# A change to a kernel

A Trainium2 kernel in Tile for eight cores. Each change is traced through the code before it is run; then its result is given, and at the end why.

## The inputs

From the reference program:

~~~python
D_MODEL = 1024
BATCH = 1
SEQ = 1024
DEPTH = 1
MEM_LEN = 256
LN_EPS = 1e-5
DN_ALPHA = (2.0 * DEPTH) ** 0.25
DN_BETA = (8.0 * DEPTH) ** -0.25
DIL_GROUPS = ((128, 1), (512, 4), (2048, 16))
N_DIL_GROUPS = 3
DIL_HEADS = 4
DIL_HEAD_DIM = 128
DIL_WIDTH = DIL_HEADS * DIL_HEAD_DIM
DIL_GROUP_COLS = N_DIL_GROUPS * DIL_HEADS * DIL_HEAD_DIM
DIL_QKV_COLS = 3 * DIL_GROUP_COLS
DIL_BLOCK = 128
REL_BUCKETS = 32
REL_MAX_DIST = 2048
HG_HEADS = 4
HG_DK = 128
HG_DV = 128
HG_WIDTH = HG_HEADS * HG_DV
HG_COLS = 4 * HG_WIDTH
HG_I_OFF = DIL_QKV_COLS + HG_WIDTH
HG_CHUNK = 64
MEM_HEADS = 4
MEM_HEAD_DIM = 128
MEM_WIDTH = MEM_HEADS * MEM_HEAD_DIM
N_BRANCHES = 3
GATE_COLS = N_BRANCHES * D_MODEL
IN_COLS = DIL_QKV_COLS + HG_COLS + MEM_WIDTH + GATE_COLS
IN_SPLITS = (DIL_QKV_COLS, DIL_QKV_COLS + HG_COLS, DIL_QKV_COLS + HG_COLS + MEM_WIDTH)
PEER_HEADS = 8
PEER_N_KEYS = 128
PEER_N_EXPERTS = PEER_N_KEYS * PEER_N_KEYS
PEER_DHALF = 128
PEER_DKEY = 2 * PEER_DHALF
def setup_float32(seed: int = 0) -> dict:
    key = jax.random.key(0)
    ks = jax.random.split(key, 18)
    f32 = jnp.float32
    def nrm(k, shape, scale):
        return jax.random.normal(k, shape, f32) * scale
    col_scale = np.ones((IN_COLS,), np.float32)
    col_scale[2 * DIL_GROUP_COLS:3 * DIL_GROUP_COLS] = DN_BETA
    col_scale[HG_I_OFF:HG_I_OFF + HG_WIDTH] = DN_BETA
    mem_scale = np.concatenate([np.ones((MEM_WIDTH,)), np.full((MEM_WIDTH,), DN_BETA)]).astype(np.float32)
    d_inv = D_MODEL ** -0.5
    return {
        'x': nrm(ks[0], (BATCH, SEQ, D_MODEL), 1.0),
        'mem': nrm(ks[1], (BATCH, MEM_LEN, D_MODEL), 1.0),
        'w_in': nrm(ks[2], (DEPTH, D_MODEL, IN_COLS), d_inv) * jnp.asarray(col_scale),
        'b_gate': nrm(ks[3], (DEPTH, GATE_COLS), 0.1),
        'w_mem_kv': nrm(ks[4], (DEPTH, D_MODEL, 2 * MEM_WIDTH), d_inv) * jnp.asarray(mem_scale),
        'rel_bias': nrm(ks[5], (REL_BUCKETS, N_DIL_GROUPS * DIL_HEADS), 0.3),
        'hgrn_lb': nrm(ks[6], (DEPTH + 1, HG_HEADS * HG_DK), 0.1),
        'hgrn_norm_w': 1.0 + nrm(ks[7], (DEPTH, HG_WIDTH), 0.05),
        'w_branch': nrm(ks[8], (DEPTH, N_BRANCHES, DIL_WIDTH, D_MODEL), DIL_WIDTH ** -0.5 * DN_BETA),
        'w_out': nrm(ks[9], (DEPTH, D_MODEL, D_MODEL), d_inv * DN_BETA),
        'ln1_g': 1.0 + nrm(ks[10], (DEPTH, D_MODEL), 0.05),
        'ln1_b': nrm(ks[11], (DEPTH, D_MODEL), 0.02),
        'w_peer_q': nrm(ks[12], (DEPTH, D_MODEL, PEER_HEADS * PEER_DKEY), d_inv),
        'peer_sub_keys': nrm(ks[13], (DEPTH, PEER_HEADS, 2, PEER_N_KEYS, PEER_DHALF), PEER_DHALF ** -0.5),
        'peer_u': nrm(ks[14], (DEPTH, PEER_N_EXPERTS, D_MODEL), d_inv),
        'peer_v': nrm(ks[15], (DEPTH, PEER_N_EXPERTS, D_MODEL), DN_BETA),
        'ln2_g': 1.0 + nrm(ks[16], (DEPTH, D_MODEL), 0.05),
        'ln2_b': nrm(ks[17], (DEPTH, D_MODEL), 0.02),
    }
def setup_float32(seed=0):
    import zlib
    import numpy as np
    out = dict(_drawn_inputs(seed))
    spreads = {}
    factors = {'b_gate': 3.343, 'rel_bias': 3.58, 'hgrn_norm_w': 3.003, 'ln2_b': 2.881}
    for name, (base, spread) in spreads.items():
        noise = np.random.default_rng([zlib.crc32(name.encode()), seed]).standard_normal(out[name].shape)
        drawn = base * np.exp(spread * noise) if base else spread * noise
        out[name] = __import__('jax').numpy.asarray(drawn.astype(out[name].dtype))
    for name, factor in factors.items():
        out[name] = (out[name] * factor).astype(out[name].dtype)
    return out
def setup_inputs():
    return {k: jnp.asarray(v).astype(jnp.bfloat16) for k, v in setup_float32(0).items()}
~~~

## The kernel

This version passes the check below. Parts that the changes do not touch are left out, as marked.

~~~python
import math
from contextlib import ExitStack
import numpy as np
import ml_dtypes
# ... lines 5 to 10 stand in the diff
F32 = mybir.dt.float32
I32 = mybir.dt.int32
X = mybir.AxisListType.X
ds = bass.ds
ALL = [list(range(8))]
ALPHA = 2.0 ** 0.25
EPS = 1e-5
NEG = -1e30
SCALE = 128 ** -0.5
# ... lines 20 to 41 left out
def _consts():
    p = np.arange(128)
    ident = np.eye(128)
    flip = np.eye(128)[::-1]
    hmask = (p[:, None] // 64 == p[None, :] // 64) & (p[None, :] >= p[:, None])
    iota = np.broadcast_to(p[None, :], (128, 128))
    ones = np.full((128, 128), 1.0 / 128)
    return np.concatenate([ident, flip, hmask, iota, ones], 1).astype(ml_dtypes.bfloat16)
def kernel(tc, ins, outs):
# ... lines 51 to 58 stand in the diff
    flag_d = nc.inline_tensor(np.repeat(np.array([[0.0], [1.0]], np.float32), 128, 1), name="halfflag")
    sel6_d = nc.inline_tensor(np.repeat(np.eye(6), 128, 1).astype(ml_dtypes.bfloat16), name="sel6")
    code = np.concatenate([np.arange(128), [16 * a + b for a in range(4) for b in range(16)], [16 * a + b for a in range(4, 16) for b in range(4)]])
    codes_d = nc.inline_tensor(code.astype(np.int32)[None], name="codes")
    neg_d = nc.inline_tensor(np.full((1, 3456), NEG).astype(ml_dtypes.bfloat16), name="negrow")
    wv_d = nc.dram_tensor("wvec_scratch", [2, 9 * 384], BF)
# ... lines 65 to 71 stand in the diff
        ident, flip, hmaskc, iota, ones = (cst[:, i * 128:(i + 1) * 128] for i in range(5))
        mhalf = P0.tile([128, 1], F32, name="mhalf")
        V.memset(mhalf[:], -0.5)
        epst = P0.tile([128, 1], F32, name="epst")
        V.memset(epst[:], EPS)
        codes = P0.tile([128, 240], I32, name="codes")
# ... lines 78 to 81 left out
        def layer_norm(pool, t, gi, out, r=slice(0, 128), act=False):
            st = pool.tile([128, 2, 6], F32, name="ln_st")
            mv = pool.tile([128, 2], F32, name="ln_mv")
            rs = pool.tile([128, 1], F32, name="ln_rs")
            for i in range(2):
                V.bn_stats(out=st[r, i], in_=t[r, i * 512:(i + 1) * 512])
            V.bn_aggr(out=mv[r], in_=st[r].rearrange("p a b -> p (a b)"))
            if act:
                S.activation(rs[r], mv[r, 1:2], AF.Sqrt, bias=epst[r])
                V.reciprocal(rs[r], rs[r])
            else:
                G.tensor_scalar(rs[r], mv[r, 1:2], EPS, None, op0=A.add)
                G.tensor_tensor(rs[r], rs[r], mhalf[r], op=A.pow)
            V.scalar_tensor_tensor(t[r], t[r], mv[r, 0:1], gi[r, 0], op0=A.subtract, op1=A.mult)
            V.scalar_tensor_tensor(out[r], t[r], rs[r], gi[r, 1], op0=A.mult, op1=A.add)
        def load_ln(n):
            lnp = P0.tile([128, 2, 1024], BF, name="lnp")
            for i in range(2):
                SY.dma_start(out=lnp[:, i], in_=ins[n + ("_g", "_b")[i]][0].partition_broadcast(128))
            return lnp
        val = P0.tile([128, 8, 2, 16], F32, name="val")
        PM = ExitStack()
        pm = PM.enter_context(tc.sbuf_pool(name="PM", bufs=1))
        gates = pm.tile([128, 3072], BF, name="gates", tag="gates")
        bg = pm.tile([6, 512], BF, name="bg")
        sel6 = pm.tile([6, 6, 128], BF, name="sel6")
        xtown = pm.tile([128, 8, 128], BF, name="xtown")
        R1 = pm.tile([128, 8, 384], BF, name="R1")
        P1 = ExitStack()
        p1 = P1.enter_context(tc.sbuf_pool(name="P1", bufs=1, side="right"))
        st = P1.enter_context(tc.sbuf_pool(name="ST", bufs=2, side="right"))
        PS = ExitStack()
        pp = PS.enter_context(tc.psum_pool(name="pp", bufs=2))
        pt = PS.enter_context(tc.psum_pool(name="pt", bufs=1))
# ... lines 116 to 128 stand in the diff
            return WG[g][:, :, i]
        def load_w(n):
            src, col = blocks[n][2:]
# ... lines 132 to 138 stand in the diff
        SY.dma_start(out=cst[:], in_=consts_d[:, :])
        onehot = p1.tile([33, 9 * 384], BF, name="onehot", tag="S1")
        relc = p1.tile([33, 3], BF, name="relc")
        V.memset(relc[:], NEG)
        G.dma_start(out=relc[0:32, :], in_=ins["rel_bias"].rearrange("r (g h) -> r g h", h=4)[:, :, ds(head, 1)].squeeze(2))
        flag = p1.tile([128, 1], F32, name="flag")
        G.dma_start(out=flag[:], in_=flag_d[ds(j, 1), :].rearrange("o p -> p o"))
        lbt = p1.tile([128, 2], BF, name="lbt")
        G.dma_start(out=lbt[:], in_=ins["hgrn_lb"][:, ds(head * 128, 128)].rearrange("l p -> p l"))
        nw = p1.tile([128, 1], BF, name="nw")
        G.dma_start(out=nw[:], in_=ins["hgrn_norm_w"][:, ds(head * 128, 128)].rearrange("l p -> p l"))
        G.dma_start(out=wv_d[0:1, :], in_=neg_d[:, :])
        ntp = [0]
        def transpose8(dst, src, evac):
            pool, name = ((pt, "tp"), (po, "o"), (pf, "f"))[ntp[0] % 3]
            ntp[0] += 1
# ... lines 155 to 177 stand in the diff
            T.matmul(ps[:, i:i + 1], onehot[:, i * 128:(i + 1) * 128], relc[:, g:g + 1], start=True, stop=True)
        wcol = p1.tile([128, 27], BF, name="wcol")
        V.tensor_copy(wcol[:], ps[:, 0:27])
        tp = pl.tile([128, 8, 128], BF, name="tpw", tag="L")
        T.transpose(tp[0:27, 0], wcol[:], ident)
        wrow = p1.tile([27, 128], BF, name="wrow")
        V.tensor_copy(wrow[:], tp[0:27, 0])
        G.dma_start(out=wv_d[1, :].rearrange("(a c) -> a c", c=128), in_=wrow[:])
        BT = p1.tile([128, 9, 256], BF, name="BT")
        wvA = bass.AP(tensor=wv_d[:, :].tensor, offset=0, ap=[[9 * 384, 2], [1, 128], [384, 9], [1, 128]])
        wvB = bass.AP(tensor=wv_d[:, :].tensor, offset=9 * 384 + 128, ap=[[1, 128], [384, 9], [1, 128]])
        G.dma_start(out=BT[:, :, 0:128], in_=wvA[ds(j, 1)].squeeze(0))
        G.dma_start(out=BT[:, :, 128:256], in_=wvB)
        ms_tiles = []
        for a in range(2):
# ... lines 193 to 238 stand in the diff
        VM = p1.tile([128, 2, 128], BF, name="VM")
        ps = pp.tile([128, 512], F32, name="acc")
        for k in range(8):
            T.matmul(ps[:, 0:256], wb("mk")[:, k], mT[:, k], start=(k == 0), stop=(k == 7))
        V.tensor_copy(KM[:], ps[:, 0:256])
        for a in range(2):
            ps = pp.tile([128, 512], F32, name="acc")
# ... lines 246 to 252 stand in the diff
            ps = pp.tile([128, 512], F32, name="acc")
            T.matmul(ps[:], sel6[:, c], bg[:], start=True, stop=False)
            for k in range(8):
                T.matmul(ps[:], xtown[:, k], wgt[:, k], start=False, stop=(k == 7))
            S.activation(gates[:, c * 512:(c + 1) * 512], ps[:], AF.Tanh, scale=0.5)
        def filler8(dst, src, evac):
            tp = pf.tile([128, 8, 128], BF, name="f")
            for k in range(8):
                T.transpose(tp[:, k], src[:, k * 128:(k + 1) * 128], ident)
            evac(dst, tp[:])
        uT = [P0.tile([128, 8, 512], BF, name=f"uT{i}", tag=f"W{i}") for i in range(4)]
        def load_u(e):
# ... lines 265 to 281 stand in the diff
            Pm = st.tile([128, 1408], BF, name="Pm")
            V.tensor_reduce(nm[:, 0:1], LA[:], axis=X, op=A.max)
            V.tensor_reduce(nm[:, 1:2], LB[:], axis=X, op=A.max)
            V.tensor_reduce(nm[:, 2:3], LC[:, 0:128], axis=X, op=A.max)
            V.tensor_reduce(nm[:, 3:4], nm[:, 0:3], axis=X, op=A.max, negate=True)
            V.tensor_reduce(nm[:, 4:5], LC[:, 128:384], axis=X, op=A.max, negate=True)
            S.activation(Pm[:, 0:512], LA[:], AF.Exp, bias=nm[:, 3:4], accum_out=zs[:, 0:1])
            S.activation(Pm[:, 512:1024], LB[:], AF.Exp, bias=nm[:, 3:4], accum_out=zs[:, 1:2])
            S.activation(Pm[:, 1024:1152], LC[:, 0:128], AF.Exp, bias=nm[:, 3:4], accum_out=zs[:, 2:3])
            S.activation(Pm[:, 1152:1408], LC[:, 128:384], AF.Exp, bias=nm[:, 4:5], accum_out=zs[:, 4:5])
            V.tensor_reduce(zs[:, 3:4], zs[:, 0:3], axis=X, op=A.add)
            V.reciprocal(zs[:, 3:5], zs[:, 3:5])
            V.tensor_scalar(Pm[:, 0:1152], Pm[:, 0:1152], zs[:, 3:4], None, op0=A.mult)
            V.tensor_scalar(Pm[:, 1152:1408], Pm[:, 1152:1408], zs[:, 4:5], None, op0=A.mult)
            PT = st.tile([128, 11, 128], BF, name="PT", bufs=1)
            for c0, n in ((0, 8), (8, 3)):
                tp = pt.tile([128, 8, 128], BF, name="tp")
                for c in range(n):
# ... lines 300 to 370 stand in the diff
            load_u(e)
        attention(1)
        for e in range(5, 8):
# ... lines 374 to 383 stand in the diff
        qe = p1.tile([128, 512], BF, name="qe")
        ke = p1.tile([128, 512], BF, name="ke")
        qa = p1.tile([128, 512], BF, name="qa")
        kl = p1.tile([128, 512], BF, name="kl")
# ... lines 388 to 399 stand in the diff
        e4 = p1.tile([128, 8, 64], F32, name="e4", tag="ht", bufs=3)
        S.activation(e4[:], aB[:], AF.Exp)
        V.tensor_tensor(qa[:], flat(e4[:]), qn[:], op=A.mult)
# ... lines 403 to 421 stand in the diff
            T.matmul(ps[:, ks], ke[:, ks], qe[:, ks], start=True, stop=True)
        V.copy_predicated(scm[:], hm[:].unsqueeze(1).to_broadcast([128, 4, 128]), ps[:].rearrange("p (a c) -> p a c", a=4))
# ... lines 424 to 430 stand in the diff
                if n < 7:
                    new = p1.tile([128, 128], F32, name="state", bufs=3)
                    V.scalar_tensor_tensor(new[:], state[:], dec[:, n:n + 1], up[:, c * 128:(c + 1) * 128], op0=A.mult, op1=A.add)
                    state = new
        attention(3)
        for e in range(12, 16):
            load_u(e)
        for hh in range(2):
            kt_ = st.tile([128, 1024], BF, name="kst", tag="xs", bufs=4)
            SY.dma_start(out=kt_[:].rearrange("p (a d) -> p a d", a=8), in_=ins["peer_sub_keys"][0].rearrange("h p n d -> n (h p) d")[:, hh * 8:(hh + 1) * 8])
            filler8(keysT[:, hh * 8:(hh + 1) * 8], kt_, V.tensor_copy)
        oT = pp.tile([128, 512], F32, name="acc")
        for kt in range(4):
            ks = slice(kt * 128, (kt + 1) * 128)
            T.matmul(oT[:, ks], iB[:, kt], scm[:, kt], start=True, stop=False)
            for c in range(2):
                n = 2 * kt + c
                T.matmul(oT[:, n * 64:(n + 1) * 64], sbf[:, n], qa[:, n * 64:(n + 1) * 64], start=False, stop=(c == 1))
        sq = p1.tile([128, 512], BF, name="sq", tag="klA")
        S.activation(sq[:], oT[:], AF.Square)
        ps = pp.tile([128, 512], F32, name="acc")
        T.matmul(ps[:], ones, sq[:], start=True, stop=True)
        rs = p1.tile([128, 512], F32, name="rs", tag="ht", bufs=3)
        S.activation(rs[:], ps[:], AF.Ln, bias=epst[:])
        S.activation(rs[:], rs[:], AF.Exp, scale=-0.5)
        gs = p1.tile([128, 512], F32, name="gs", tag="ht", bufs=3)
# ... lines 457 to 467 stand in the diff
        wout = [chunk([128, 8, 512], ins["w_out"][0].rearrange("(k p) d -> p k d", p=128)[:, :, dh * 512:(dh + 1) * 512]) for dh in range(2)]
# ... lines 469 to 475 stand in the diff
        for dh in range(2):
            sl = slice(dh * 512, (dh + 1) * 512)
            m0, m1 = mt[:, 2 * dh], mt[:, 2 * dh + 1]
            for g in range(3):
                ps = pp.tile([128, 512], F32, name="acc")
                for h in range(4):
                    T.matmul(ps[:], R1s[:, h, g], wbr[g][:, h, sl], start=(h == 0), stop=(h == 3))
                V.scalar_tensor_tensor(m0 if g == 0 else m1, gates[:, g * 1024 + dh * 512:g * 1024 + (dh + 1) * 512], 1.0, ps[:], op0=A.add, op1=A.mult)
                if g == 1:
                    V.tensor_tensor(m0, m0, m1, op=A.add)
                if g == 2:
                    V.tensor_tensor(mg[:, sl], m0, m1, op=A.add)
            tp = pt.tile([128, 8, 128], BF, name="tp")
            for k in range(4):
                T.transpose(tp[:, k], mg[:, (dh * 4 + k) * 128:(dh * 4 + k + 1) * 128], ident)
            S.mul(mgT[:, dh * 4:dh * 4 + 4], tp[:, 0:4], 0.5)
        res = pm.tile([128, 1024], F32, name="res", tag="mt")
        lst = pm.tile([128, 2, 6], F32, name="lst")
        mv = pm.tile([128, 2], F32, name="mv")
        rs1 = pm.tile([128, 1], F32, name="rs1")
        for dh in range(2):
            sl = slice(dh * 512, (dh + 1) * 512)
            ps = pp.tile([128, 512], F32, name="acc")
            for k in range(8):
                T.matmul(ps[:], mgT[:, k], wout[dh][:, k], start=(k == 0), stop=(k == 7))
            V.scalar_tensor_tensor(res[:, sl], xown[:, sl], ALPHA, ps[:], op0=A.mult, op1=A.add)
            V.bn_stats(out=lst[:, dh], in_=res[:, sl])
        V.bn_aggr(out=mv[:], in_=lst[:].rearrange("p a b -> p (a b)"))
        G.tensor_scalar(rs1[:], mv[:, 1:2], EPS, None, op0=A.add)
        G.tensor_tensor(rs1[:], rs1[:], mhalf[:], op=A.pow)
        hbf = pm.tile([128, 1024], BF, name="hbf", tag="mg")
        halves = [slice(dh * 512, (dh + 1) * 512) for dh in range(2)]
        for sl in halves:
            V.scalar_tensor_tensor(res[:, sl], res[:, sl], mv[:, 0:1], ln1[:, 0, sl], op0=A.subtract, op1=A.mult)
        for dh, sl in enumerate(halves):
            V.scalar_tensor_tensor(hbf[:, sl], res[:, sl], rs1[:], ln1[:, 1, sl], op0=A.mult, op1=A.add)
            tp = pt.tile([128, 8, 128], BF, name="tp")
            for k in range(4):
                T.transpose(tp[:, k], hbf[:, (dh * 4 + k) * 128:(dh * 4 + k + 1) * 128], ident)
            (S.copy if dh == 0 else V.tensor_copy)(hT[:, dh * 4:dh * 4 + 4], tp[:, 0:4])
        qT = pm.tile([128, 2, 16, 128], BF, name="qT", tag="gates")
        sc = pm.tile([128, 16, 128], F32, name="sc", tag="mt")
        wqv = ins["w_peer_q"][0].rearrange("(k p) c -> p k c", p=128)
        for q4 in range(4):
            wq = chunk([128, 8, 512], wqv[:, :, q4 * 512:(q4 + 1) * 512])
            ps = pp.tile([128, 512], F32, name="acc")
# ... lines 522 to 525 left out
            S.copy(qh, ps[:])
            V.tensor_tensor(ql, ps[:], qh, op=A.subtract)
# ... lines 528 to 539 left out
        V.scalar_tensor_tensor(hres[:], res[:], rs1[:], ln1[:, 1], op0=A.mult, op1=A.add)
# ... lines 541 to 543 left out
        P2 = top.enter_context(tc.sbuf_pool(name="P2", bufs=1, reuse_waits="tile"))
        pg = top.enter_context(tc.psum_pool(name="pg", bufs=2, reuse_waits="tile"))
        pt2 = top.enter_context(tc.psum_pool(name="pt2", bufs=2, reuse_waits="tile"))
        pa = top.enter_context(tc.psum_pool(name="pa", bufs=4, reuse_waits="tile"))
# ... lines 548 to 551 left out
        with tc.collective(replica_groups=ALL, shared_outs=[hTa[:]], sems=1) as cc:
            (recv,) = cc.sems
            cc.remote_dma_broadcast_einops(hTa[:], hT[:].rearrange("p k s -> p (k s)"), remote_sem=recv, repeat="R p f -> S p R f")
            cc.wait_inc(recv, 16, acquire=[hTa[:]])
# ... lines 556 to 558 left out
        V.tensor_tensor(cand[:, :, 0:64].rearrange("p h (a b) -> p h a b", a=4),
                        val[:, :, 0, 0:4].unsqueeze(3).to_broadcast([128, 8, 4, 16]),
                        val[:, :, 1:2, :].to_broadcast([128, 8, 4, 16]), op=A.add)
        V.tensor_tensor(cand[:, :, 64:112].rearrange("p h (a b) -> p h a b", a=12),
                        val[:, :, 0, 4:16].unsqueeze(3).to_broadcast([128, 8, 12, 4]),
                        val[:, :, 1:2, 0:4].to_broadcast([128, 8, 12, 4]), op=A.add)
# ... lines 565 to 575 left out
        V.tensor_tensor(gt[:], topv[:], topv[:, :, 0:1].to_broadcast([128, 8, 16]), op=A.subtract)
# ... lines 577 to 586 left out
        for p in range(2):
# ... lines 588 to 590 left out
            V.tensor_tensor(eq[:].rearrange("p (h k) a -> p h k a", h=8), eq[:].rearrange("p (h k) a -> p h k a", h=8),
                            il[:, :, p:p + 1, :].to_broadcast([128, 8, 16, 16]), op=A.mult)
            for n in (8, 4, 2):
                V.tensor_tensor(eq[:, :, 0:n], eq[:, :, 0:n], eq[:, :, n:2 * n], op=A.add)
            V.tensor_tensor(sel[:, p], eq[:, :, 0], eq[:, :, 1], op=A.add)
# ... lines 596 to 598 left out
        def u_block(e, halves=(0, 1)):
            for th_ in halves:
                ps = pa.tile([128, 512], F32, name="u")
# ... lines 602 to 604 left out
        def g_group(i):
            pc, t8 = divmod(i, 4)
            t0 = i * 8
            oab = P2.tile([128, 2, 8, 128], BF, name="oab", tag="ob", bufs=3)
# ... lines 609 to 613 left out
            V.tensor_tensor(vw(ob), vw(ob), bc(2), op=A.mult)
            for half in range(2):
# ... lines 616 to 619 left out
                dst = Gs[:, pc].rearrange("p c (i s) -> p s (c i)", s=32)[:, s0:s0 + 4, :]
                S.copy(dst, ps[:])
            if t8 == 3:
                with tc.collective(replica_groups=ALL, shared_outs=[Gr[:, pc]], sems=1) as cc:
                    (recv,) = cc.sems
                    cc.remote_dma_broadcast_einops(Gr[:, pc], Gs[:, pc], remote_sem=recv, rearrange="R p S f -> S p R f")
                    cc.wait_inc(recv, 16, acquire=[Gr[:, pc]])
        with tc.manual_schedule(engines={mybir.EngineType.PE, mybir.EngineType.Activation}):
            for e in range(5):
                u_block(e)
            S.activation(gt[:], gt[:], AF.Exp)
            for e in range(5, 7):
                u_block(e)
            V.tensor_reduce(gz[:], gt[:], axis=X, op=A.add)
            V.reciprocal(gz[:], gz[:])
            V.tensor_tensor(sel[:, 2].rearrange("p (h k) -> p h k", h=8), gt[:], gz[:].unsqueeze(2).to_broadcast([128, 8, 16]), op=A.mult)
            tp = pt2.tile([128, 8, 128], BF, name="tp2")
            for i in range(3):
                T.transpose(tp[:, i], sel[:, i], ident)
            V.tensor_copy(selT[:], tp[:, 0:3].unsqueeze(3).to_broadcast([128, 3, 128, 2]))
# ... lines 640 to 645 left out
        for pc in range(4):
            for e in range(0, 16, 4):
                ga = GA[:, e:e + 4, pc]
                V.tensor_tensor(ga, ga, Gr[:, pc].rearrange("p r (e s) -> p e r s", s=32)[:, e:e + 4], op=A.mult)
        pv = ins["peer_v"][0].rearrange("(e p) d -> p e d", p=128)
        for i in range(4):
            if i >= 2:
                vv.append(P0.tile([128, 4, 1024], BF, name=f"vv{i}", tag=f"W{i - 2}"))
            SY.dma_start(out=vv[i][:], in_=pv[:, i * 4:(i + 1) * 4, :])
        fin = P2.tile([128, 1024], F32, name="fin", tag="fin")
        fo = P2.tile([128, 1024], BF, name="fo", tag="ff")
        fa = P2.tile([128, 8, 1024], BF, name="fa", tag="sB")
        ros = []
        def finish_piece(pc):
            rows = slice(pc * 32, (pc + 1) * 32)
            ro = ros[pc]
            tp = pt2.tile([128, 8, 128], BF, name="tp2")
            for d in range(8):
                T.transpose(tp[rows, d], ro[:, d], ident)
            V.scalar_tensor_tensor(fin[rows], hres[rows], ALPHA, tp[rows].rearrange("p d c -> p (d c)"), op0=A.mult, op1=A.add)
            layer_norm(P2, fin, ln2, fo[:], rows, act=True)
        def gather(rows):
            with tc.collective(replica_groups=ALL, shared_outs=[fa[rows]], sems=1) as cc:
# ... lines 669 to 675 stand in the diff
                ro = P2.tile([128, 8, 32], BF, name="ro", bufs=3)
                for d2 in range(4):
                    ps = pa.tile([128, 512], F32, name="u")
                    for d1 in range(2):
                        dc = slice((d2 * 2 + d1) * 128, (d2 * 2 + d1 + 1) * 128)
                        for e in range(16):
                            T.matmul(ps[:, d1 * 256:(d1 + 1) * 256], vv[e // 4][:, e % 4, dc], GA[:, e, pc].rearrange("p r s -> p (r s)"), start=(e == 0), stop=(e == 15))
                    (V.tensor_copy if d2 % 2 else S.copy)(pr[:].rearrange("p r d s -> p d r s")[:, d2 * 2:d2 * 2 + 2], ps[:].rearrange("p (d r s) -> p d r s", d=2, r=8))
                    if pc and d2 == 1:
                        finish_piece(pc - 1)
                mesh.tile_mesh_einops_device(tc, ro[:].rearrange("p d s -> p (d s)"), pr[:].rearrange("p r d s -> p r (d s)"), reduce="R p S f -> S p f", op=A.add, replica_groups=ALL)
                ros.append(ro)
# ... lines 688 to 691 left out
~~~

## The check

Each version is built for the chip and then run in the instruction-level simulator with its race detector on. The run must end, and the outputs must be finite and agree with the reference within bounds. A version can fail by a data race, a semaphore race, a deadlock, NaN or inf, wrong values, a read of memory that it has not written, or a refusal by the build. The simulator fills memory that was never written with NaN and refuses most reads of bytes that still belong to an earlier tile. Tile gives a tile its slot at its first write; tiles of one tag take their slots in the order in which the code first writes them, while other ready work may be reordered; a deadlock over slots is found when the kernel is built. The race detector takes semaphore waits and drains, with what follows from them, as order. Queue order serves between TensorE's matmuls and transposes, except in the row-tile case below; on another engine it does not order a compute instruction's write after an earlier compute instruction's read, whatever the distance. It also counts as data races, when nothing orders them, two engines on one PSUM bank and 32-partition quadrant, reads included; two matmuls from different row tiles of one tiling mode into one bank and quadrant; and two Pool instructions in which different Q7 cores both read or both write the same 16 partitions, the cores being counted from each operand's start partition. A wait on an engine's compute instruction covers its earlier compute instructions. Most reads of SBUF or PSUM bytes last written under another tensor's name are refused, padding included.

## Change 1, to the kernel above

~~~diff
--- before.py
+++ after.py
@@ -5,6 +5,9 @@
 import concourse.bass as bass
 from concourse import mybir
 from concourse.kernels.custom_comms import mesh
+from concourse.kernels.custom_comms.operand import DstId, remote_transfer
+from concourse.kernels.custom_comms.subchip_allgather import plan as pair_plan
+from concourse.libnrt import TRN2_NUM_CORES_PER_NODE, PhysicalAddress
 A = mybir.AluOpType
 AF = mybir.ActivationFunctionType
 BF = mybir.dt.bfloat16
@@ -51,8 +54,8 @@
     nc = tc.nc
     V, S, G, T, SY = nc.vector, nc.scalar, nc.gpsimd, nc.tensor, nc.sync
     pid = nc.partition_id()
-    j = pid // 4
-    b_own = pid % 4
+    j = pid % 2
+    b_own = pid // 2
     head = b_own
     onehot_d = nc.inline_tensor(_bias_onehot(), name="bias_onehot")
     consts_d = nc.inline_tensor(_consts(), name="consts")
@@ -65,7 +68,7 @@
     w_in = ins["w_in"][0]
     xv = ins["x"][0].rearrange("(H s b) d -> H b s d", H=2, b=4)
     xn = ins["x"][0].rearrange("(H a p) d -> H a p d", H=2, p=128)
-    out_v = outs[0][0].rearrange("(j s b) d -> s j b d", j=2, b=4)
+    out_v = outs[0][0].rearrange("(j s b) d -> s b j d", j=2, b=4)
     with ExitStack() as top:
         P0 = top.enter_context(tc.sbuf_pool(name="P0", bufs=1))
         cst = P0.tile([128, 640], BF, name="cst")
@@ -116,13 +119,13 @@
         pl = PS.enter_context(tc.psum_pool(name="pl", bufs=3))
         po = PS.enter_context(tc.psum_pool(name="po", bufs=1))
         pf = PS.enter_context(tc.psum_pool(name="pf", bufs=1))
-        XT = [pm.tile([128, 8, 512], BF, name=f"XT{i}", tag=f"C{3 + i}") for i in range(2)]
+        XT = pm.tile([128, 8, 512], BF, name="XT", tag="C3")
         WG = [P0.tile([128, 8, 4, 128], BF, name=f"W{i}", tag=f"W{i}") for i in range(4)]
         wv = w_in.rearrange("(k p) c -> p k c", p=128)
         wm = ins["w_mem_kv"][0].rearrange("(k p) c -> p k c", p=128)
-        blocks = {"k0": (0, 0, wv, 1536), "q0": (0, 1, wv, 0), "k1": (0, 2, wv, 2048), "k2": (0, 3, wv, 2560),
+        blocks = {"f": (0, 0, wv, 4608), "k0": (0, 1, wv, 1536), "k1": (0, 2, wv, 2048), "k2": (0, 3, wv, 2560),
                   "v0": (1, 0, wv, 3072), "v1": (1, 1, wv, 3584), "v2": (1, 2, wv, 4096), "hi": (1, 3, wv, 5120),
-                  "q1": (2, 0, wv, 512), "q2": (2, 1, wv, 1024), "f": (2, 2, wv, 4608), "hq": (2, 3, wv, 5632),
+                  "q0": (2, 0, wv, 0), "q1": (2, 1, wv, 512), "q2": (2, 2, wv, 1024), "hq": (2, 3, wv, 5632),
                   "g": (3, 0, wv, 6144), "mq": (3, 1, wv, 6656), "mk": (3, 2, wm, 0), "mv": (3, 3, wm, 512)}
         def wb(n):
             g, i = blocks[n][:2]
@@ -132,7 +135,7 @@
             SY.dma_start(out=wb(n), in_=src[:, :, ds(head * 128 + col, 128)])
         n_chunk = [0]
         def chunk(shape, src):
-            t = pm.tile(shape, BF, name="chunk", tag=f"C{n_chunk[0] % 5}")
+            t = pm.tile(shape, BF, name="chunk", tag=f"C{(0, 1, 2, 4, 3)[n_chunk[0] % 5]}")
             n_chunk[0] += 1
             SY.dma_start(out=t[:], in_=src)
             return t
@@ -155,23 +158,18 @@
             tp = pool.tile([128, 8, 128], BF, name=name)
             for k in range(8):
                 T.transpose(tp[:, k], src[:, k * 128:(k + 1) * 128], ident)
-            evac(dst, tp[:])
-        xs_tiles = {}
-        for slot in range(2):
-            for b in range(4):
-                xs = st.tile([128, 1024], BF, name="xs", bufs=4)
-                sl = j if slot == 0 else 1 - j
-                SY.dma_start(out=xs[:], in_=xn[ds(sl, 1), b].squeeze(0))
-                xs_tiles[slot, b] = xs
-                if slot == 0 and b == 3:
-                    load_w("k0")
-                    SY.dma_start(out=onehot[:], in_=onehot_d[:, :])
-                    for i in ("q0", "k1"):
-                        load_w(i)
-                transpose8(XT[slot][:, :, b * 128:(b + 1) * 128], xs, V.tensor_copy if b % 2 == 0 else S.copy)
-        for i in ("q1", "k2", "q2", "v0", "v1", "v2"):
+            return evac(dst, tp[:])
+        for b in range(4):
+            xs = st.tile([128, 1024], BF, name="xs", bufs=4)
+            SY.dma_start(out=xs[:], in_=xn[ds(j, 1), b].squeeze(0))
+            if b == 3:
+                load_w("f")
+                load_w("hi")
+                SY.dma_start(out=onehot[:], in_=onehot_d[:, :])
+            first = transpose8(XT[:, :, b * 128:(b + 1) * 128], xs, V.tensor_copy if b % 2 == 0 else S.copy)
+        for i in ("k0", "k1", "k2", "v0", "v1", "v2", "q0", "q1", "q2"):
             load_w(i)
-        V.tensor_copy(xtown[:], XT[0][:].rearrange("p k (s b) -> p k s b", b=4)[:, :, :, ds(b_own, 1)].squeeze(3))
+        V.tensor_copy(xtown[:], XT[:].rearrange("p k (s b) -> p k s b", b=4)[:, :, :, ds(b_own, 1)].squeeze(3))
         ps = pl.tile([128, 512], F32, name="L")
         for i in range(27):
             g = 0 if i < 21 else i // 3 - 6
@@ -193,46 +191,102 @@
             ms = st.tile([128, 1024], BF, name="ms", tag="xs", bufs=4)
             SY.dma_start(out=ms[:], in_=ins["mem"][0, a * 128:(a + 1) * 128, :])
             ms_tiles.append(ms)
-        for i in ("mk", "mv", "mq", "f", "hq", "hi", "g"):
+        for i in ("mk", "mv", "mq", "hq", "g"):
             load_w(i)
         SY.dma_start(out=bg[:], in_=ins["b_gate"][0].rearrange("(a c) -> a c", a=6))
         SY.dma_start(out=sel6[:], in_=sel6_d[:, :].rearrange("a (b c) -> a b c", b=6))
-        def proj_d(n, slot, evac, c0=0):
+        hA1 = p1.tile([128, 4], F32, name="hA1")
+        dl = p1.tile([128, 1], F32, name="dl")
+        G.tensor_tensor(dl[:], lbt[:, 0:1], lbt[:, 1:2], op=A.subtract)
+        with tc.issue_after(first.ins if hasattr(first, 'ins') else first):
+            S.activation(dl[:], dl[:], AF.Tanh, scale=0.5)
+        G.tensor_scalar(hA1[:, 0:1], dl[:], 0.25, 0.75, op0=A.mult, op1=A.add)
+        G.tensor_scalar(hA1[:, 1:2], dl[:], -0.25, 0.25, op0=A.mult, op1=A.add)
+        G.tensor_scalar(hA1[:, 2:3], hA1[:, 0:1], -1.0, 1.0, op0=A.mult, op1=A.add)
+        G.tensor_scalar(hA1[:, 3:4], hA1[:, 1:2], -1.0, None, op0=A.mult)
+        nwh = p1.tile([128, 1], F32, name="nwh")
+        G.tensor_scalar(nwh[:], nw[:], 0.5, None, op0=A.mult)
+        rmask = p1.tile([128, 2, 512], BF, name="rmask")
+        G.memset(rmask[:], 1.0)
+        G.memset(rmask[:, 0].rearrange("p (n c) -> p n c", c=64)[:, :, 0:1], 0.0)
+        iB = p1.tile([128, 4, 128], BF, name="iB")
+        ihz = p1.tile([128, 4, 2, 128], BF, name="ihz")
+        G.memset(ihz[:], 0.0)
+        scm = p1.tile([128, 4, 128], BF, name="scm")
+        G.memset(scm[:], 0.0)
+        hm = p1.tile([128, 128], mybir.dt.uint16, name="hm")
+        V.tensor_copy(hm[:], hmaskc)
+        def proj_d(n, evac):
             ps = pp.tile([128, 512], F32, name="acc")
             for k in range(8):
-                T.matmul(ps[:, 0:512 - c0], wb(n)[:, k], XT[slot][:, k, c0:512], start=(k == 0), stop=(k == 7))
-            evac(ps[:, 0:512 - c0])
+                T.matmul(ps[:], wb(n)[:, k], XT[:, k], start=(k == 0), stop=(k == 7))
+            evac(ps[:])
+        PK = p1.tile([128, 2560], BF, name="PK")
+        PA = p1.tile([128, 2560], BF, name="PA")
+        kk = lambda t: t[:, 0:1024].rearrange("p (g s) -> p g s", g=2)
+        vk = lambda t: t[:, 1152:2176].rearrange("p (b g c) -> p b g c", b=4, g=2)
+        sk = lambda t: t[:, 2304:2560].bitcast(F32)
         QT = p1.tile([128, 4, 512], BF, name="QT")
         K0B = p1.tile([128, 512], BF, name="K0B")
-        K0A = p1.tile([128, 128], BF, name="K0A")
-        K12 = p1.tile([128, 2, 2, 512], BF, name="K12")
-        first = []
-        proj_d("k0", 0, lambda p: first.append(S.copy(K0B[:], p)))
-        proj_d("q0", 0, lambda p: S.mul(QT[:, 0], p, SCALE))
-        proj_d("k1", 0, lambda p: V.tensor_copy(K12[:, 0, 1], p))
-        proj_d("k0", 1, lambda p: S.copy(K0A[:], p), c0=384)
-        proj_d("k1", 1, lambda p: V.tensor_copy(K12[:, 0, 0], p))
-        proj_d("q1", 0, lambda p: S.mul(QT[:, 1], p, SCALE))
-        proj_d("k2", 0, lambda p: V.tensor_copy(K12[:, 1, 1], p))
-        proj_d("k2", 1, lambda p: V.tensor_copy(K12[:, 1, 0], p))
-        proj_d("q2", 0, lambda p: S.mul(QT[:, 2], p, SCALE))
-        VB = p1.tile([128, 4, 3, 128], BF, name="VB")
-        VA = p1.tile([128, 4, 2, 128], BF, name="VA")
-        V0A = p1.tile([128, 128], BF, name="V0A")
+        VB = p1.tile([128, 4, 128], BF, name="VB")
+        th = p1.tile([128, 512], F32, name="th")
+        key = p1.tile([128, 512], F32, name="key")
+        aB = p1.tile([128, 8, 64], F32, name="aB")
+        aF = p1.tile([128, 512], F32, name="aF")
+        ekF = p1.tile([128, 512], F32, name="ekF", tag="ht", bufs=3)
+        klF = p1.tile([128, 512], BF, name="klF", tag="klA")
+        proj_d("f", lambda p: S.activation(th[:], p, AF.Tanh, scale=0.5))
+        V.tensor_scalar(key[:], th[:], hA1[:, 3:4], hA1[:, 2:3], op0=A.mult, op1=A.add)
+        S.activation(th[:], th[:], AF.Ln, scale=hA1[:, 1:2], bias=hA1[:, 0:1])
+        V.tensor_tensor_scan(aF[:], rmask[:, 1], th[:], 0.0, op0=A.mult, op1=A.add)
+        S.activation(ekF[:], aF[:], AF.Exp, scale=-1.0, bias=aF[:, 511:512])
+        V.tensor_tensor(klF[:], ekF[:], key[:], op=A.mult)
+        ps = pp.tile([128, 512], F32, name="acc")
+        for kt in range(4):
+            for k in range(8):
+                T.matmul(ps[:, kt * 128:(kt + 1) * 128], XT[:, k, 128 * kt:128 * kt + 128], WG[1][:, k, 3, :], start=(k == 0), stop=(k == 7))
+        pi = ps[:].rearrange("p (a c) -> p a c", a=4)
+        S.copy(iB[:], pi)
+        V.tensor_copy(ihz[0:64, :, 0], pi[0:64])
+        V.tensor_copy(ihz[64:128, :, 1], pi[64:128])
+        proj_d("k0", lambda p: S.copy(K0B[:], p))
+        G.tensor_copy(PK[:, 1024:1152], K0B[:, 384:512])
+        for g in (1, 2):
+            proj_d(f"k{g}", lambda p: V.tensor_copy(kk(PK)[:, g - 1], p))
         for b in range(4):
             ps = pp.tile([128, 512], F32, name="acc")
             for k in range(8):
-                T.matmul(ps[:, 0:384], XT[0][:, k, b::4], WG[1][:, k, 0:3, :], start=(k == 0), stop=(k == 7))
-            V.tensor_copy(VB[:, b].rearrange("p a c -> p (a c)"), ps[:, 0:384])
-            ps = pp.tile([128, 512], F32, name="acc")
-            for k in range(8):
-                T.matmul(ps[:, 0:256], XT[1][:, k, b::4], WG[1][:, k, 1:3, :], start=(k == 0), stop=(k == 7))
-            S.copy(VA[:, b].rearrange("p a c -> p (a c)"), ps[:, 0:256])
+                T.matmul(ps[:, 0:384], XT[:, k, b::4], WG[1][:, k, 0:3, :], start=(k == 0), stop=(k == 7))
+            S.copy(VB[:, b], ps[:, 0:128])
+            V.tensor_copy(vk(PK)[:, b], ps[:, 128:384].rearrange("p (g c) -> p g c", g=2))
         ps = pp.tile([128, 512], F32, name="acc")
         for k in range(8):
-            T.matmul(ps[:, 0:128], XT[1][:, k, 384:512], WG[1][:, k, 0, :], start=(k == 0), stop=(k == 7))
-        S.copy(V0A[:], ps[:, 0:128])
-        mT = p1.tile([128, 8, 256], BF, name="mT", tag="key")
+            T.matmul(ps[:, 0:128], XT[:, k, 384:512], WG[1][:, k, 0, :], start=(k == 0), stop=(k == 7))
+        S.copy(PK[:, 2176:2304], ps[:, 0:128])
+        tp = pt.tile([128, 8, 128], BF, name="tp")
+        for kt in range(4):
+            T.transpose(tp[:, kt], klF[:, kt * 128:(kt + 1) * 128], ident)
+        klFT = p1.tile([128, 4, 128], BF, name="klFT")
+        V.tensor_copy(klFT[:], tp[:, 0:4])
+        ps = pp.tile([128, 512], F32, name="acc")
+        for kt in range(4):
+            T.matmul(ps[:, 0:128], klFT[:, kt], iB[:, kt], start=(kt == 0), stop=(kt == 3))
+        V.tensor_copy(sk(PK), ps[:, 0:128])
+        node = TRN2_NUM_CORES_PER_NODE
+        with (tc.collective(replica_groups=ALL, shared_outs=[PA[:]], sems=2) as cc,
+              tc.spectator_scope("pair_exchange", notify=False)):
+            arrived, passed = cc.sems
+            sig = cc.remote_sem_update_broadcast(passed).ins
+            for arm in tc.SwitchCoreId([mybir.EngineType.Pool], n=node if pair_plan(2, 0) == pair_plan(2, 1) else 4 * node):
+                (w,) = [w for w in pair_plan(2, arm.node_id_4 & 1)[arm.pa.phys].writes if w.dst != arm.pa.phys]
+                pa_ = PhysicalAddress.from_phys(w.dst)
+                cc.remote_dma_fused([remote_transfer(dst_ids=[DstId(rid=pa_.rid, pnc=pa_.pnc)], dma_engine_mask=w.engines,
+                                                     remote_sem=arrived.sem, src=PK[:], dst=PA[:])])
+            cc.wait_inc(arrived, 8, acquire=[PA[:]])
+            cc.wait_inc(passed, sig.remote_sem_inc(), acquire=[PA[:]])
+        for g in range(3):
+            proj_d(f"q{g}", lambda p: S.mul(QT[:, g], p, SCALE))
+        mT = p1.tile([128, 8, 256], BF, name="mT")
         for a in range(2):
             transpose8(mT[:, :, a * 128:(a + 1) * 128], ms_tiles[a], V.tensor_copy)
         KM = p1.tile([128, 256], BF, name="KM")
@@ -246,7 +300,7 @@
             for k in range(8):
                 T.matmul(ps[:, 0:128], mT[:, k, a * 128:(a + 1) * 128], wb("mv")[:, k], start=(k == 0), stop=(k == 7))
             V.tensor_copy(VM[:, a], ps[:, 0:128])
-        proj_d("mq", 0, lambda p: S.mul(QT[:, 3], p, SCALE))
+        proj_d("mq", lambda p: S.mul(QT[:, 3], p, SCALE))
         wg = w_in.rearrange("(k p) c -> p k c", p=128)
         def gate(c):
             wgt = chunk([128, 8, 512], wg[:, :, 7168 + c * 512:7168 + (c + 1) * 512])
@@ -265,17 +319,18 @@
             us = st.tile([128, 1024], BF, name="us", tag="xs", bufs=4)
             SY.dma_start(out=us[:], in_=ins["peer_u"][0, e * 128:(e + 1) * 128, :])
             filler8(uT[e // 4][:, :, (e % 4) * 128:(e % 4 + 1) * 128], us, V.tensor_copy if e % 2 else S.copy)
-        S1 = p1.tile([128, 2, 4, 3, 128], BF, name="S1", tag="S1")
+        S1 = p1.tile([128, 4, 2, 3, 128], BF, name="S1", tag="S1")
         def attention(b):
             LA, LB, LC = (pl.tile([128, 512], F32, name="L") for _ in range(3))
             bs = slice(b, 512, 4)
             T.matmul(LA[:], flip, BT[:, 3 - b:7 - b, 128:256], start=True, stop=False)
             T.matmul(LA[:], QT[:, 0, bs], K0B[:].rearrange("p (s b) -> p b s", b=4), start=False, stop=True)
             T.matmul(LB[:], flip, BT[:, 7:9, :], start=True, stop=False)
-            T.matmul(LB[:, 0:256], QT[:, 1, bs], K12[:, 0, :, bs], start=False, stop=False)
-            T.matmul(LB[:, 256:512], QT[:, 2, bs], K12[:, 1, :, bs], start=False, stop=True)
+            for g in range(2):
+                for i, kt in enumerate((PA, PK)):
+                    T.matmul(LB[:, g * 256 + i * 128:g * 256 + (i + 1) * 128], QT[:, 1 + g, bs], kk(kt)[:, g, bs], start=False, stop=(g + i == 2))
             T.matmul(LC[:, 0:128], flip, BT[:, 3 - b:7 - b, 96:128].rearrange("p v s -> p s v"), start=True, stop=False)
-            T.matmul(LC[:, 0:128], QT[:, 0, bs], K0A[:], start=False, stop=True)
+            T.matmul(LC[:, 0:128], QT[:, 0, bs], PA[:, 1024:1152], start=False, stop=True)
             T.matmul(LC[:, 128:384], QT[:, 3, bs], KM[:], start=True, stop=True)
             nm = st.tile([128, 5], F32, name="nm")
             zs = st.tile([128, 5], F32, name="zs")
@@ -300,71 +355,26 @@
                     T.transpose(tp[:, c], Pm[:, (c0 + c) * 128:(c0 + c + 1) * 128], ident)
                 V.tensor_copy(PT[:, c0:c0 + n], tp[:, 0:n])
             o = po.tile([128, 512], F32, name="o")
-            vs = [VB[:, i, 0] for i in range(4)] + [VA[:, b, 0], VB[:, b, 1], VA[:, b, 1], VB[:, b, 2], V0A[:]]
+            vs = [VB[:, i] for i in range(4)] + [vk(PA)[:, b, 0], vk(PK)[:, b, 0], vk(PA)[:, b, 1], vk(PK)[:, b, 1], PA[:, 2176:2304]]
             for i, vt in enumerate(vs):
                 T.matmul(o[:, 0:128], vt, PT[:, i], start=(i == 0), stop=(i == 8))
             for i in range(2):
                 T.matmul(o[:, 128:256], VM[:, i], PT[:, 9 + i], start=(i == 0), stop=(i == 1))
-            S.copy(S1[:, 0, b, 0:3:2, :], o[:, 0:256].rearrange("p (a c) -> p a c", a=2))
-        hA1 = p1.tile([128, 4], F32, name="hA1")
-        dl = p1.tile([128, 1], F32, name="dl")
-        G.tensor_tensor(dl[:], lbt[:, 0:1], lbt[:, 1:2], op=A.subtract)
-        with tc.issue_after(first[0].ins if hasattr(first[0], 'ins') else first[0]):
-            S.activation(dl[:], dl[:], AF.Tanh, scale=0.5)
-        G.tensor_scalar(hA1[:, 0:1], dl[:], 0.25, 0.75, op0=A.mult, op1=A.add)
-        G.tensor_scalar(hA1[:, 1:2], dl[:], -0.25, 0.25, op0=A.mult, op1=A.add)
-        G.tensor_scalar(hA1[:, 2:3], hA1[:, 0:1], -1.0, 1.0, op0=A.mult, op1=A.add)
-        G.tensor_scalar(hA1[:, 3:4], hA1[:, 1:2], -1.0, None, op0=A.mult)
-        nwh = p1.tile([128, 1], F32, name="nwh")
-        G.tensor_scalar(nwh[:], nw[:], 0.5, None, op0=A.mult)
-        rmask = p1.tile([128, 2, 512], BF, name="rmask")
-        G.memset(rmask[:], 1.0)
-        G.memset(rmask[:, 0].rearrange("p (n c) -> p n c", c=64)[:, :, 0:1], 0.0)
-        iA = p1.tile([128, 4, 128], BF, name="iA")
-        iB = p1.tile([128, 4, 128], BF, name="iB")
-        ihz = p1.tile([128, 4, 2, 128], BF, name="ihz")
-        G.memset(ihz[:], 0.0)
-        scm = p1.tile([128, 4, 128], BF, name="scm")
-        G.memset(scm[:], 0.0)
-        hm = p1.tile([128, 128], mybir.dt.uint16, name="hm")
-        V.tensor_copy(hm[:], hmaskc)
-        th = p1.tile([128, 2, 512], F32, name="th")
-        key = p1.tile([128, 2, 512], F32, name="key", tag="key")
-        lf = th
-        for slot in (1, 0):
-            proj_d("f", slot, lambda p: S.activation(th[:, slot], p, AF.Tanh, scale=0.5))
-        V.tensor_scalar(key[:], th[:], hA1[:, 3:4], hA1[:, 2:3], op0=A.mult, op1=A.add)
-        S.activation(lf[:], th[:], AF.Ln, scale=hA1[:, 1:2], bias=hA1[:, 0:1])
-        aB = p1.tile([128, 8, 64], F32, name="aB")
-        aA = p1.tile([128, 512], F32, name="aA")
-        V.tensor_tensor_scan(aA[:], rmask[:, 1], lf[:, 1], 0.0, op0=A.mult, op1=A.add)
-        V.tensor_tensor_scan(aB[:].rearrange("p n c -> p (n c)"), rmask[:, 0], lf[:, 0], 0.0, op0=A.mult, op1=A.add)
+            S.copy(S1[:, b, 0, 0:3:2, :], o[:, 0:256].rearrange("p (a c) -> p a c", a=2))
         def flat(t):
             return t.rearrange("p n c -> p (n c)")
         for e in range(2):
             load_u(e)
         attention(0)
+        V.tensor_tensor_scan(flat(aB[:]), rmask[:, 0], th[:], 0.0, op0=A.mult, op1=A.add)
         qn = p1.tile([128, 512], BF, name="qn")
         gn = p1.tile([128, 512], BF, name="gn")
         tg = p1.tile([128, 512], BF, name="tg")
-        proj_d("hq", 0, lambda p: S.copy(qn[:], p))
-        for slot in (1, 0):
-            ps = pp.tile([128, 512], F32, name="acc")
-            for kt in range(4):
-                for k in range(8):
-                    lhs = XT[slot][:, k, 128 * kt:128 * kt + 128]
-                    T.matmul(ps[:, kt * 128:(kt + 1) * 128], lhs, WG[1][:, k, 3, :], start=(k == 0), stop=(k == 7))
-            pv_ = ps[:].rearrange("p (a c) -> p a c", a=4)
-            if slot == 1:
-                S.copy(iA[:], pv_)
-            else:
-                S.copy(iB[:], pv_)
-                V.tensor_copy(ihz[0:64, :, 0], pv_[0:64])
-                V.tensor_copy(ihz[64:128, :, 1], pv_[64:128])
+        proj_d("hq", lambda p: S.copy(qn[:], p))
         def evac_g(p):
             S.activation(tg[:], p, AF.Tanh, scale=0.5)
             V.tensor_copy(gn[:], p)
-        proj_d("g", 0, evac_g)
+        proj_d("g", evac_g)
         for c in range(3):
             gate(c)
         for e in range(2, 5):
@@ -374,10 +384,6 @@
             load_u(e)
         for c in range(3, 6):
             gate(c)
-        ekA = p1.tile([128, 512], F32, name="ekA", tag="ht", bufs=3)
-        klA = p1.tile([128, 512], BF, name="klA", tag="klA")
-        S.activation(ekA[:], aA[:], AF.Exp, scale=-1.0, bias=aA[:, 511:512])
-        V.tensor_tensor(klA[:], ekA[:], key[:, 1], op=A.mult)
         df = p1.tile([128, 8, 64], F32, name="df", tag="ht", bufs=3)
         e1 = p1.tile([128, 8, 64], F32, name="e1", tag="ht", bufs=3)
         e2 = p1.tile([128, 8, 64], F32, name="e2", tag="ht", bufs=3)
@@ -388,12 +394,12 @@
         dec = p1.tile([128, 8], F32, name="dec")
         V.tensor_tensor(df[:], aB[:, :, 63:64].to_broadcast([128, 8, 64]), aB[:], op=A.subtract)
         S.activation(e1[:], df[:], AF.Exp)
-        V.tensor_tensor(kl[:], flat(e1[:]), key[:, 0], op=A.mult)
+        V.tensor_tensor(kl[:], flat(e1[:]), key[:], op=A.mult)
         S.activation(dec[:], aB[:, :, 63:64].squeeze(2), AF.Exp)
         df2 = p1.tile([128, 8, 64], F32, name="df2", tag="ht", bufs=3)
         V.tensor_tensor(df2[:], aB[:], aB[:, :, 31:32].to_broadcast([128, 8, 64]), op=A.subtract)
         S.activation(e2[:], df2[:], AF.Exp, scale=-1.0)
-        V.tensor_tensor(ke[:], flat(e2[:]), key[:, 0], op=A.mult)
+        V.tensor_tensor(ke[:], flat(e2[:]), key[:], op=A.mult)
         e3 = p1.tile([128, 8, 64], F32, name="e3", tag="ht", bufs=3)
         S.activation(e3[:], df2[:], AF.Exp)
         V.tensor_tensor(qe[:], flat(e3[:]), qn[:], op=A.mult)
@@ -403,19 +409,14 @@
         attention(2)
         for e in range(8, 12):
             load_u(e)
-        klT = p1.tile([128, 8, 128], BF, name="klT")
+        klT = p1.tile([128, 4, 128], BF, name="klT")
         tp = pt.tile([128, 8, 128], BF, name="tp")
         for kt in range(4):
-            T.transpose(tp[:, kt], klA[:, kt * 128:(kt + 1) * 128], ident)
-        for kt in range(4):
-            T.transpose(tp[:, 4 + kt], kl[:, kt * 128:(kt + 1) * 128], ident)
-        V.tensor_copy(klT[:], tp[:])
+            T.transpose(tp[:, kt], kl[:, kt * 128:(kt + 1) * 128], ident)
+        V.tensor_copy(klT[:], tp[:, 0:4])
         sbf = p1.tile([128, 8, 128], BF, name="sbf")
         state = p1.tile([128, 128], F32, name="state", bufs=3)
-        ps = pp.tile([128, 512], F32, name="acc")
-        for kt in range(4):
-            T.matmul(ps[:, 0:128], klT[:, kt], iA[:, kt], start=(kt == 0), stop=(kt == 3))
-        V.tensor_scalar(state[:], ps[:, 0:128], flag[:], None, op0=A.mult)
+        V.tensor_scalar(state[:], sk(PA), flag[:], None, op0=A.mult)
         ps = pp.tile([128, 512], F32, name="acc")
         for kt in range(4):
             ks = slice(kt * 128, (kt + 1) * 128)
@@ -424,7 +425,7 @@
         for hh in range(2):
             up = pp.tile([128, 512], F32, name="acc")
             for i in range(2):
-                T.matmul(up[:, i * 256:(i + 1) * 256], klT[:, 4 + 2 * hh + i], ihz[:, 2 * hh + i], start=True, stop=True)
+                T.matmul(up[:, i * 256:(i + 1) * 256], klT[:, 2 * hh + i], ihz[:, 2 * hh + i], start=True, stop=True)
             for c in range(4):
                 n = 4 * hh + c
                 S.copy(sbf[:, n], state[:])
@@ -457,11 +458,11 @@
         V.scalar_tensor_tensor(gs[:], tg[:], 1.0, gn[:], op0=A.add, op1=A.mult)
         V.scalar_tensor_tensor(gs[:], gs[:], nwh[:], oT[:], op0=A.mult, op1=A.mult)
         for dst in range(2):
-            V.tensor_tensor(S1[:, dst, :, 1, :].rearrange("p b s -> p s b"), gs[:].rearrange("p (s b) -> p s b", b=4), rs[:].rearrange("p (s b) -> p s b", b=4), op=A.mult)
-        G.tensor_copy(S1[:, 1, :, 0:3:2, :], S1[:, 0, :, 0:3:2, :])
+            V.tensor_tensor(S1[:, :, dst, 1, :].rearrange("p b s -> p s b"), gs[:].rearrange("p (s b) -> p s b", b=4), rs[:].rearrange("p (s b) -> p s b", b=4), op=A.mult)
+        G.tensor_copy(S1[:, :, 1, 0:3:2, :], S1[:, :, 0, 0:3:2, :])
         with tc.collective(replica_groups=ALL, shared_outs=[R1[:]], sems=1) as cc:
             (recv,) = cc.sems
-            cc.remote_dma_broadcast_einops(R1[:], S1[:].rearrange("p h b g s -> p (h b) (g s)"), remote_sem=recv, rearrange="R p S f -> S p R f")
+            cc.remote_dma_broadcast_einops(R1[:], S1[:].rearrange("p b h g s -> p (b h) (g s)"), remote_sem=recv, rearrange="R p S f -> S p R f")
             cc.wait_inc(recv, 16, acquire=[R1[:]])
         SY.dma_start(out=xown[:], in_=xv[ds(j, 1), ds(b_own, 1)].squeeze(0).squeeze(0))
         wbr = [chunk([128, 4, 1024], ins["w_branch"][0, g].rearrange("(h p) d -> p h d", p=128)) for g in range(3)]
@@ -469,7 +470,7 @@
         ln1 = load_ln("ln1")
         SY.dma_start(out=codes[:], in_=codes_d[0].partition_broadcast(128))
         R1s = pm.tile([128, 4, 3, 128], BF, name="R1s")
-        V.tensor_copy(R1s[:], R1[:, ds(j * 4, 4), :].rearrange("p h (g s) -> p h g s", g=3))
+        V.tensor_copy(R1s[:], R1[:].rearrange("p (h j) c -> p h j c", j=2)[:, :, ds(j, 1), :].squeeze(2).rearrange("p h (g s) -> p h g s", g=3))
         mg = pm.tile([128, 1024], BF, name="mg", tag="mg")
         mt = pm.tile([128, 4, 512], F32, name="mt", tag="mt")
         mgT = pm.tile([128, 8, 128], BF, name="mgT")
@@ -669,7 +670,7 @@
                 (recv,) = cc.sems
                 cc.remote_dma_broadcast_einops(fa[rows], fo[rows], remote_sem=recv, repeat="R p f -> S p R f")
                 cc.wait_inc(recv, 16, acquire=[fa[rows]])
-            SY.dma_start(out=out_v[rows], in_=fa[rows].rearrange("p (j b) d -> p j b d", j=2))
+            SY.dma_start(out=out_v[rows], in_=fa[rows].rearrange("p (b j) d -> p b j d", j=2))
         with tc.manual_schedule(engines={mybir.EngineType.PE, mybir.EngineType.Activation}):
             for pc in range(4):
                 pr = P2.tile([128, 8, 8, 32], BF, name="pr", tag="ob", bufs=3)
~~~

### Trace

1. Hunks in order.
 - Imports: `remote_transfer`, `DstId`, `pair_plan`, `PhysicalAddress`.
 - Core map: `j = pid % 2`, `b_own = pid // 2`; `out_v` becomes s b j d.
 - One `XT` (tag C3); block table reshuffled; chunk tags run 0,1,2,4,3; `transpose8` returns its evacuation.
 - Own half only is loaded; `PK`, `PA` [128, 2560] are new; the forget path and carried state move forward; a pair exchange uses two semaphores.
 - `proj_d` loses `slot`; `attention` reads `PK`/`PA`; `S1` is [4, 2, 3, 128].
 - `klT` halves; the state comes from `sk(PA)`; `S1`, `R1` and `fa` views are re-indexed.

2. Core map. Core 0 has j=0, b=0; core 5 has j=1, b=2; core 7 has j=1, b=3. Does every index built on source or destination rank follow? `S1` goes out as `"p b h g s -> p (b h) (g s)"`, so the block for rank 5 is b=2, h=1, which is that core's `b_own` and `j`. On arrival R1's middle index is the sender, `(h j)`, and `ds(j, 1)` keeps senders 1, 3, 5, 7 for core 5: four heads of its own half. The final `fa` index is the sender `(b j)`, against `out_v` as s b j d; both slices are [32, 4, 2, 1024]. These maps agree.

3. Does `S1` carry the right bytes? `S.copy(S1[:, b, 0, 0:3:2, :], ...)` fills h=0 for g 0 and 2, `G.tensor_copy(S1[:, :, 1, 0:3:2, :], ...)` duplicates into h=1, and the `dst` loop writes g=1 in both. All 4×2×3×128 elements have a writer before the broadcast.

4. Block table. f, k0, k1, k2 are W0; v0..v2 and hi W1 0..3; q0, q1, q2, hq W2; g, mq, mk, mv W3. Every name is loaded once: f and hi inside the loop at b=3, nine after it, then mk, mv, mq, hq, g. `WG[1][:, k, 3, :]` is still hi. Could `uT` take a W slot too soon? `load_u(0)` (W0) follows the k2 projection; `load_u(4)` (W1) follows v and hi; e=8 (W2) follows hq; e=12 (W3) follows g, mq, mk, mv. No later first write stands ahead of a needed read.

5. Chunk tags. Gates c=0..5 take C0, C1, C2, C4, C3, C0. XT holds C3 until the xtown copy and the projections through `proj_d("g", evac_g)`, all written before gate(4). wbr gets C1, C2, C4 and wout C3, C0; each is 8192 bytes per partition. No slot cycle arises.

6. `first` is assigned four times; at b=3 the evacuation is `S.copy`, so `issue_after` has an Activation instruction as anchor and `S.activation(dl...)` comes behind it on that same engine. `lbt` was loaded earlier. No loop.

7. Is all of `PK` written before it is sent? Columns 0:512 and 512:1024 come from g=1 and 2 (the lambda is called at once, so `g - 1` is 0, then 1). 1024:1152 come from `G.tensor_copy(PK[:, 1024:1152], K0B[:, 384:512])`, SBUF to SBUF on Pool. 1152:2176 come from `vk(PK)[:, b]`, four b's of 256. 2176:2304 come from `S.copy`, and 2304:2560 through the F32 view of 128 elements at byte 4608, a multiple of 4. No NaN hole remains.

8. Forget path. `th` is tanh, `key` is read from it, then Ln in place gives the log gate. Scan with `rmask[:, 1]` (ones, set by Pool before) gives `aF`; exp(aF[511] − aF) times key gives `klF`. Four transposes give `klFT`, and four matmuls with `iB`, start at kt=0 and stop at kt=3, give the end state. For a j=1 core the partner's half 0 state is what the removed `klA`/`iA` product held. A j=0 core multiplies finite data by `flag` 0. `aB` scans `th` later, and nothing rewrites `th` after Ln.

9. Tags: `ekF` takes the first "ht" slot, as `ekA` did, and the other tiles of the tag take their slots in code order: df, e1, df2, e2, e3, e4, rs, gs. `klF` and `sq` share klA; `sq` comes long after the transposes of `klF`. `mT` has its own slot now, so no release is owed to `key`.

10. PSUM: pools sum to 2+1+3+1+1 = 8 banks, unchanged. The ps bank read by `S.copy(iB...)` and then V, and by `S.copy(VB...)` and then V, is one tile used by two engines, the collision the Trainium skill's PSUM page warns of; Tile serialises same-bank pairs of one tensor, so both evacuations come in order.

11. Attention. LB starts with flip over all 512 columns, which sets the bits. Then columns 0:128 (PA, g=0), 128:256 (PK, g=0), 256:384 (PA, g=1) and 384:512 (PK, g=1) add, stop at g+i=2. This is the old order, A first. LC reads `PA[:, 1024:1152]`, the partner's K0 tokens 384:512. The nine values are in step: four VB, then A/B for v1, A/B for v2, then `PA[:, 2176:2304]`. For j=0 the NEG row chosen by `wvA[ds(j, 1)]` masks PA columns, and PA is finite.

12. The exchange. Each core sends `PK` into the other's `PA`; own writes are skipped by `w.dst != arm.pa.phys`. Reads of `PA` follow both `wait_inc(..., acquire=[PA[:]])`. Can the wait of 8 pass early or never? It equals one increment per engine if `w.engines` names eight; the plan's mask is not printed. `arrived` has a single sender, so no other increment can fill it; `passed` is separate and its count is taken from `sig.remote_sem_inc()`. The DMA page's warning about two transfers on one semaphore thus does not apply. Does the partner's `PA` hold anything earlier? P1 opens first on its side, and `PA` is listed in `shared_outs`. Whether phys pairs match pid pairs 2k, 2k+1 rests on `pair_plan(2, ...)`, also not printed; the Trainium skill does put neighbouring cores 2k and 2k+1 on one SEngine.

13. Space, per partition in p1. Gone: K12 4096, VB 2048, VA 2048, K0A and V0A 512, iA 1024, th 2048, key 2048, klT 1024, that is 14848. New: PK and PA 10240, mT 4096, klFT 1024, that is 15360. Growth is 512 bytes; the total cannot be formed because some tiles are left out.

14. Weighing. No printed line yields a missing writer, a wrong index or a slot cycle. The riskiest new access is the partner's write into `PA`, closed by `cc.wait_inc(arrived, 8, acquire=[PA[:]])`. What stays open is the engine count behind 8, the pair plan and the 512 bytes. The forecast is a pass, with a hang or a semaphore complaint at the exchange as the likeliest failure.

Verdict before the run: it passes the check (chance of passing: 73 in 100).

### Result

The version produced NaN or inf.

~~~text
concourse.bass_interp.WorkerFailure: Worker process crashed during simulation: 1 (exit code 1), 2 (exit code 1), 3 (exit code 1), 4 (exit code 1), 5 (exit code 1), 6 (exit code 1), 7 (exit code 1), 8 (exit code 1)
Worker 1 raised bass_rust.NonfiniteError: PK_291 has 69 nan elements, 0.02105712890625%
(The other workers' errors are in this exception's `raised`, and on stderr.)
~~~

## Trying a fix

Worker 1 reports 69 NaN elements in `PK`; the other workers' errors are not printed. `PK` is BF [128, 2560], 327680 elements, and 69 of them are exactly 0.02105712890625%. The change's line `sk = lambda t: t[:, 2304:2560].bitcast(F32)` lets `V.tensor_copy(sk(PK), ps[:, 0:128])` store 16384 fp32 words there. `src=PK[:]` then reads them as BF, so each low mantissa half is taken for a number. Of 65536 patterns 254 are NaN, which predicts about 64 from 16384 nearly random halves. Unwritten columns would fail as a read of memory that it has not written, not with a count of NaN elements. The state is likely finite; the payload's type is wrong. The repair must supply real BF values: a rounded part and its remainder fill the same 256 columns. A retyped tile would touch every view. No other printed bitcast crosses the exchange.

~~~diff
--- before.py
+++ after.py
@@ -226,5 +226,5 @@
         kk = lambda t: t[:, 0:1024].rearrange("p (g s) -> p g s", g=2)
         vk = lambda t: t[:, 1152:2176].rearrange("p (b g c) -> p b g c", b=4, g=2)
-        sk = lambda t: t[:, 2304:2560].bitcast(F32)
+        sk = lambda t: t[:, 2304:2560].rearrange("p (a c) -> p a c", a=2)
         QT = p1.tile([128, 4, 512], BF, name="QT")
         K0B = p1.tile([128, 512], BF, name="K0B")
@@ -272,5 +272,6 @@
         for kt in range(4):
             T.matmul(ps[:, 0:128], klFT[:, kt], iB[:, kt], start=(kt == 0), stop=(kt == 3))
-        V.tensor_copy(sk(PK), ps[:, 0:128])
+        V.tensor_copy(sk(PK)[:, 0], ps[:, 0:128])
+        V.tensor_tensor(sk(PK)[:, 1], ps[:, 0:128], sk(PK)[:, 0], op=A.subtract)
         node = TRN2_NUM_CORES_PER_NODE
         with (tc.collective(replica_groups=ALL, shared_outs=[PA[:]], sems=2) as cc,
@@ -417,5 +418,6 @@
         sbf = p1.tile([128, 8, 128], BF, name="sbf")
         state = p1.tile([128, 128], F32, name="state", bufs=3)
-        V.tensor_scalar(state[:], sk(PA), flag[:], None, op0=A.mult)
+        V.tensor_tensor(state[:], sk(PA)[:, 0], sk(PA)[:, 1], op=A.add)
+        V.tensor_scalar(state[:], state[:], flag[:], None, op0=A.mult)
         ps = pp.tile([128, 512], F32, name="acc")
         for kt in range(4):
~~~

Every column of `PK` now holds BF numbers, so the send finds no NaN unless a real one exists. The sum of the two parts restores the state to about sixteen bits, finer than the BF `sbf` made from it. Space and transfer size stay the same, and only two Vector instructions are added. The main risk is the exchange that the NaN hid: the unprinted engine mask behind the count 8, the pair plan and the order of the remote write. Chance of passing: 77 in 100.

The patched version passed the check.

The run confirms the cause, and that the exchange with its count of 8 passes. The patch meets the check's rule with data that are valid BF, but on a chip, where the patched version was not run, it mainly quiets the check: the raw words would have arrived whole. It gives up the exact fp32 state for rounding plus remainder. "The repair must supply real BF values" is too strong: a tile declared F32 could also hold finite words.

## Why change 1 failed

The rule is inferred from the message and its count: for most reads, what is read as bf16 from a tile declared bf16 has to be finite as bf16, whatever type wrote it. The likely reader is `src=PK[:]` in `cc.remote_dma_fused`. Before the change no fp32 word lay in a bf16 tile here: each core formed the state itself, and it went from PSUM straight into `state`, which is F32.

On a chip only the checker objects: the DMA page makes a plain copy a move of bytes, here bf16 to bf16 without a cast, and `sk(PA)` would read the same fp32 back (not run).

The trace in hindsight. Step 7 went wrong. It asked whether every column of `PK` is written, noted "2304:2560 through the F32 view of 128 elements at byte 4608, a multiple of 4", and closed with "No NaN hole remains". Written and aligned was taken to mean finite. Nobody asked what the fp32 bits look like under the tile's own dtype.

Two printed lines were enough to raise the question: the `BF` in the declaration of `PK` beside `.bitcast(F32)` in `sk`.

Step 12 shares the gap: it weighs the exchange by its counts, its pairing and what `PA` held before, not by what the sent bytes are as bf16. Step 11's "PA is finite" holds for the columns that attention reads, which are true bf16 data; as bf16 it fails only for the last 256. Step 14 ranked the exchange's count and the 512 bytes first; the patched version leaves both as they were and passes.

To carry over. When a change packs fp32 values into a bf16 tile through a bitcast and then sends or reads the tile under its bf16 name, check the bit patterns as bf16: about one random low half in 258 is a NaN to a checker that tests what is read as bf16.
